# A change to a kernel

A Trainium2 kernel in raw Bass. Each change is traced through the code before it is run; then its result is given, and at the end why.

## The inputs

From the reference program:

~~~python
D_MODEL = 1024
BATCH = 1
SEQ = 512
DEPTH = 2
MEM_LEN = 256
D_MIX = D_MODEL
GLA_WIDTH = 3 * D_MIX // 8
GLA_HEADS = 4
GLA_DV = GLA_WIDTH // GLA_HEADS
GLA_DK = GLA_DV // 2
GLA_RANK = 16
GLA_TAU = 16.0
GLA_CHUNK = 64
DSA_WIDTH = 3 * D_MIX // 8
DSA_DH = 64
DSA_HEADS = DSA_WIDTH // DSA_DH
IDX_HEADS = 8
IDX_DIM = 64
TOPK_MAX = 256
Q_BLOCK = 128
CONV_CH = D_MIX - GLA_WIDTH - DSA_WIDTH
CONV_WIDTH = 31
NUM_BUCKETS = 32
MAX_DISTANCE = 128
X_HEADS = 4
X_DH = 64
N_GROUPS = 4
EXPERTS_PER_GROUP = 4
N_EXPERTS = N_GROUPS * EXPERTS_PER_GROUP
TOPK_EXPERTS = 2
D_EXPERT = 512
NORM_EPS = 1e-6
IN_SIZES = (GLA_HEADS * GLA_DK, GLA_HEADS * GLA_DK, GLA_WIDTH, GLA_RANK, GLA_WIDTH,
            DSA_WIDTH, DSA_WIDTH, DSA_WIDTH, IDX_HEADS * IDX_DIM, IDX_DIM, IDX_HEADS,
            2 * CONV_CH)
D_IN = sum(IN_SIZES)
kernel_name = "hybrid_gla_dsa_conformer_hmoe"
~~~

The reference program's inputs, by name, type and shape:

~~~text
x: float32 [1, 512, 1024]
mem: float32 [1, 256, 1024]
rel_bias: float32 [32, 6]
norm_mix: float32 [2, 1024]
w_in: float32 [2, 1024, 3416]
gla_wa2: float32 [2, 16, 192]
gla_ba: float32 [2, 192]
gla_onorm: float32 [2, 96]
dsa_qnorm: float32 [2, 64]
dsa_knorm: float32 [2, 64]
conv_w: float32 [2, 31, 256]
conv_b: float32 [2, 256]
conv_ln_g: float32 [2, 256]
conv_ln_b: float32 [2, 256]
w_out: float32 [2, 1024, 1024]
norm_x: float32 [2, 1024]
norm_mem: float32 [2, 1024]
w_cq: float32 [2, 1024, 256]
w_ckv: float32 [2, 1024, 512]
x_qnorm: float32 [2, 64]
x_knorm: float32 [2, 64]
w_co: float32 [2, 256, 1024]
norm_ffn: float32 [2, 1024]
w_rg: float32 [2, 1024, 4]
b_rg: float32 [2, 4]
w_re: float32 [2, 1024, 16]
b_re: float32 [2, 16]
w_gate: float32 [2, 16, 1024, 512]
w_up: float32 [2, 16, 1024, 512]
w_down: float32 [2, 16, 512, 1024]
~~~

## The kernel

This version passes the check below. Parts that the changes do not touch are left out, as marked.

~~~python
from contextlib import ExitStack
import concourse.bass as bass
from concourse import mybir
import numpy as np
F32 = mybir.dt.float32
I32 = mybir.dt.int32
U32 = mybir.dt.uint32
U8 = mybir.dt.uint8
F32R = mybir.dt.float32r
ALU = mybir.AluOpType
ACT = mybir.ActivationFunctionType
AX = mybir.AxisListType.X
P = 128
D, S, L, M = 1024, 512, 2, 256
KD = D // P
NT = S // P
GH, GK, GV, RANK = 4, 48, 96, 16
AH, AD = 6, 64
IH, ID = 8, 64
TOPK = S // 4
CC, CW = 256, 31
XH, XD = 4, 64
NB, MAXD = 32, 128
NG, EG, E, F = 4, 4, 16, 512
PAIRS = 2 * S
MAXB = E + (PAIRS - E) // P
MINB = E
NBC = MAXB + 1
EPS = 1e-6
SLOT = KD * 512
NSLOT = 3
# ... lines 32 to 40 left out
CHUNKS = [
# ... lines 42 to 51 left out
LOADED = [sum(w for _, _, w in c) for c in CHUNKS]
def host_constants():
# ... lines 54 to 56 left out
    before = (p < c).astype(np.float32)
# ... lines 58 to 62 left out
    onehot = (bucket[None, :] == np.arange(NB)[:, None]) & (dist >= 0)[None, :]
    onehot = onehot.astype(np.float32)
# ... lines 65 to 73 left out
    heads = [((P * a + p) // GV == (P * b + c) // GV).astype(np.float32) for a, b in HEAD_PAIRS]
    return cf, onehot, np.stack(masks, 1).reshape(P, -1).astype(np.uint8), np.concatenate(heads, 1)
GC = GH * GV // P
HEAD_PAIRS = [(a, b) for b in range(GC) for a in range(GC) if any(P * a < GV * (h + 1) and GV * h < P * (a + 1) and
                                                                  P * b < GV * (h + 1) and GV * h < P * (b + 1) for h in range(GH))]
PC = dict(gmix=0, gx=8, gmem=16, gffn=24, ba=32, dqn=35, dkn=36, clg=37, clb=39, cqn=41, ckn=42, cb=43, onorm=45)
NPC = 48
# ... lines 81 to 83 left out
        for name, src, n, w in (("gmix", "norm_mix", KD, P), ("gx", "norm_x", KD, P), ("gmem", "norm_mem", KD, P),
                                ("gffn", "norm_ffn", KD, P), ("clg", "conv_ln_g", 2, P),
                                ("clb", "conv_ln_b", 2, P), ("cb", "conv_b", 2, P)):
            cols[0:w, l, PC[name]:PC[name] + n] = np.asarray(inputs[src])[l].reshape(n, w).T
        for name, src in (("dqn", "dsa_qnorm"), ("dkn", "dsa_knorm"), ("cqn", "x_qnorm"), ("ckn", "x_knorm")):
# ... lines 89 to 98 left out
def program(nc, A, out):
    ctx = ExitStack()
    with ctx:
        def sb(name, shape, dt=F32):
            return ctx.enter_context(nc.sbuf_tensor(name, shape, dt))
        def sem(name):
            s = ctx.enter_context(nc.semaphore(name))
            sems.append(s)
            return s
        def view(t, off, *shape, rows=P):
            n = int(np.prod(shape))
            ap = t[0:rows, off:off + n]
            names = "abcd"[:len(shape)]
            if len(shape) > 1:
                ap = ap.rearrange(f"p ({' '.join(names)}) -> p {' '.join(names)}",
# ... lines 114 to 119 stand in the diff
        ones = sb("ones", [P, P])
        toep = sb("toep", [P, AH, 2 * P])
        bfar = sb("bfar", [P, AH])
# ... lines 123 to 136 left out
        before, iota = cf[:, 2 * P:3 * P], cf[:, 3 * P:4 * P]
# ... lines 138 to 142 left out
        psw = ctx.enter_context(nc.psum_tensor("ps", [P, 8 * 512], F32))
        ps = [psw[:, 512 * i:512 * i + 512] for i in range(8)]
        bline = nc.dram_tensor("bias_line", [AH * 384], F32, kind="Internal").ap()
# ... lines 146 to 171 stand in the diff
        s_hr = [sem(f"hrows_stored{i}") for i in range(NT)]
        mix_sems = list(sems)
        s_used, s_head, s_split = ([sem(f"{n}_{q}") for q in ("gate", "up", "down")]
                                   for n in ("products_done", "head_done", "rest_done"))
        s_raw = [[sem(f"raw_in_{q}{j}") for j in range(2)] for q in ("gate", "up", "down")]
# ... lines 177 to 189 left out
        def engine(eng, own):
            def do(ins, mark=None, wait=True):
                s = sN[mark] if mark else own
                count[s] = count.get(s, 0) + 1
                ins.then_inc(s, 1)
                if wait:
                    eng.wait_ge(s, count[s])
            return do
        def root(do, out, src, n, mark, wait=True):
            do(nc.scalar.activation(out, src, ACT.Sqrt, bias=epst[0:out.shape[0], :], scale=1.0 / n), mark, wait=wait)
        def inverse_roots(act, do, banks, n, summed, mark, rows=P, outs=None):
            for m, bank in enumerate(banks):
                act.wait_ge(sN[summed], m + 1)
                do(nc.scalar.activation(ps[bank][0:rows, :], ps[bank][0:rows, :], ACT.Ln, bias=epst[0:rows, :], scale=1.0 / n))
            for m, bank in enumerate(banks):
                out = outs[m][0:rows, :] if outs else ps[bank][0:rows, :]
                do(nc.scalar.activation(out, ps[bank][0:rows, :], ACT.Exp, scale=-0.5), mark, wait=False)
        place = [-(-nc.sbuf_base // 32) * 32]
        def lay(name, shape, dt=F32):
            t = nc.alloc_sbuf_tensor_at(name, shape, dt, offset=place[0])
            place[0] += 4 * int(np.prod(shape[1:]))
            return t
        slots_at = place[0]
# ... lines 213 to 218 stand in the diff
        sel = lay("sel", [P, NT, S])
        sq = lay("sq", [P, 2, S])
        rs = lay("rs", [P, 2, S])
        KINDS = (("w_gate", KD, F), ("w_up", KD, F), ("w_down", F // P, D))
        place[0] = slots_at + 3 * 4 * SLOT
        raw = [view(arena, i * SLOT, c, w) for i, (_, c, w) in enumerate(KINDS)]
        wh = [lay(f"head_{n}", [P, c, w], F32R) for n, c, w in KINDS]
        wl = [lay(f"rest_{n}", [P, c, w], F32R) for n, c, w in KINDS]
# ... lines 227 to 230 left out
        yb = lay("yb", [P, D])
        behind = place_of_sel + 4 * (3 * S + KD * LOADED[0])
# ... lines 233 to 238 stand in the diff
        line, onehot = view(arena, up + 3072, 384, rows=AH), view(arena, up + 3456, 384, rows=NB)
        def chunk_at(n):
            return view(arena, n % NSLOT * SLOT, KD, 512) if n else view(w_first, 0, KD, LOADED[0])
        def load_chunk(sp, l, n):
            w_in = A["w_in"][l:l + 1].rearrange("o (c p) n -> p (o c) n", p=P)
            for dst, col, width in CHUNKS[n]:
                sp.dma_start(chunk_at(n)[:, :, dst:dst + width], w_in[:, :, col:col + width]).then_inc(s_w[n % NSLOT], 16)
# ... lines 246 to 249 left out
        LOW, HIGH, LAST = 0, 1, 2
        SUMS = [(LOW, 0), (HIGH, 0), (LOW, 1), (HIGH, 1), (LAST, 0), (LOW, 2), (HIGH, 2), (LAST, 1), (LOW, 3), (HIGH, 3), (LAST, 2),
                (LAST, 3)]
        def summed(l, k, t):
            return len(SUMS) * l + SUMS.index((k, t)) + 1
# ... lines 255 to 257 left out
        def add_rows(dve, l, k, t):
            xt = x[:, t, :]
            if k == LAST:
                dve.wait_ge(sN["hot_out"], t + 1)
                dve.wait_ge(s_add, summed(l, HIGH, t))
                rows, g = psw[:, 512 * LAST_BANK(t):512 * LAST_BANK(t) + D], gates[:, t, 1:2]
            else:
# ... lines 265 to 267 left out
                rows, g = ya[k][t], early[:, t:t + 1] if k == HIGH else gates[:, t, 0:1]
# ... lines 269 to 275 left out
        def row_inverse(dve, do, t, mark=None):
            dve.wait_ge(sN["rows_root"], t + 1)
            do(nc.vector.reciprocal(small[:, 12 + t:13 + t], small[:, 4 + t:5 + t]), mark, wait=mark is None)
        def row_out(dve, do, l, t, q, mark):
            dve.wait_ge(sN["rows_tr"], 2 * t + q + 1)
            at = NPC * l + PC["gmix"] + 4 * q
# ... lines 282 to 294 left out
        for l in range(L):
            def pc(name, i=0, rows=P):
                at = NPC * l + PC[name] + i
                return vecs[0:rows, at:at + 1]
            def gains(name, c, n):
                at = NPC * l + PC[name] + c
                return vecs[:, at:at + n].unsqueeze(2).to_broadcast([P, n, P])
            convw, wa2 = taps[:, l, :, :], wa2s[:, l, :, :]
            wide = [rs[:, 0, :], rs[:, 1, :], sq[:, 0, :], sq[:, 1, :]]
            ik2 = sq[:, 1, :]
            gq, gk, b = (view(arena, up + 1024 * i, 2, S) for i in range(3))
            gv = view(arena, up + 3072, NT, GH * GV)
            gr = view(arena, up + 4608, GC, S)
            AT = view(arena, up + 6656, NT, GH, P)
            qexp, kdecT, kdec = view(arena, 0, 2, S), view(arena, 1024, NT - 1, 2, P), view(arena, 1792, 2, S)
# ... lines 310 to 316 left out
            one_head = view(arena, up + 8704 + 2 * (S + CW - 1) + 2 * S, len(HEAD_PAIRS), P)
# ... lines 318 to 320 left out
            dq, dk = view(scratch, 3072, 3, S), view(scratch, 4608, 3, S)
            dv = view(scratch, 6144, NT, AH * AD)
# ... lines 323 to 348 left out
            JOBS = [(0, 0, ID + RANK + IH, "T", "ik", 0)]
# ... lines 350 to 353 left out
            BEFORE_STEPS = len(JOBS)
            JOBS += [(6, P * i, P, "T", "ca", i) for i in range(2)] + [(6, CC + P * i, P, "T", "cg", i) for i in range(2)]
            JOBS += [(7, 0, GH * GV, "tok", "gv", i) for i in range(NT)]
            JOBS += [(None, 0, P, "kt", "kt", i) for i in range(2)]
            JOBS += [(8, 0, P, "T", "gr", 0)] + [(None, 0, P, "upd", "upd", c) for c in range(3)]
# ... lines 359 to 364 stand in the diff
                        ca=lambda i: cin[:, i, CW - 1:], cg=lambda i: csig[:, i, :], dq=lambda i: dq[:, i, :],
                        dk=lambda i: dk[:, i, :], dv=lambda i: dv[:, i, :], gq=lambda i: gq[:, i, :],
                        gk=lambda i: gk[:, i, :], gv=lambda i: gv[:, i, :], gr=lambda i: gr[:, i, :],
                        kt=lambda i: kdecT[:, :, i, :])
            AFTER_IDX = done("iq")
            STEPS = [(i, h) for i in range(NT) for h in range(AH)]
# ... lines 371 to 376 stand in the diff
            for n in range(BEFORE_STEPS, NJ):
                for c in range(KD if JOBS[n][0] is not None else 1):
# ... lines 379 to 405 left out
            with nc.Block() as block:
                @block.sync
                def _(sp):
                    if l:
                        sp.sem_clear(numbers(moe_sems))
                    else:
                        for t in range(NT):
                            sp.dma_start(x[:, t, :], A["x"][0, P * t:P * t + P, :]).then_inc(s_xt[t], 16)
                        for n in range(NSLOT):
                            load_chunk(sp, l, n)
# ... lines 416 to 422 stand in the diff
                        if n == NSLOT and l == 0:
                            sp.wait_ge(s_line, 2)
                            sp.dma_start(bline.rearrange("(h j) -> h j", j=384), line).then_inc(s_toep, 16)
                            sp.wait_ge(s_toep, 16)
                            sp.dma_start(skew[0:P * AH * 384].rearrange("(p i) -> p i", p=P),
                                         bass.AP(tensor=bline.tensor, offset=0, ap=[[0, P], [1, AH * 384]])).then_inc(s_toep, 16)
                            sp.wait_ge(s_toep, 32)
                            sp.dma_start(bfar[:, :], A["rel_bias"][NB - 1:NB, :].to_broadcast([P, AH]))\
                              .then_inc(s_toep, 16)
# ... lines 432 to 439 stand in the diff
                    sp.wait_ge(sN["proj_done"], done("o"))
                    sp.dma_start(view(arena, 0, GC, D), w[:, 0:GC, :]).then_inc(sN["wo_in"], 16)
                    sp.dma_start(wo[KD - 1], w[:, KD - 1, :]).then_inc(sN["wo_in"], 16)
                    sp.wait_ge(sN["proj_done"], NJ)
                    sp.dma_start(mem, A["mem"][0].rearrange("(n p) d -> p n d", p=P)).then_inc(sN["mem_in"], 16)
# ... lines 445 to 451 stand in the diff
                @block.tensor
                def _(pe):
                    if l == 0:
                        pe.wait_ge(s_const, 16)
                        for t in range(NT):
                            row_turned(pe, t)
# ... lines 458 to 463 stand in the diff
                        first = JOBS.index(next(j for j in JOBS if j[0] == chunk))
                        if n == first and 0 in chunks:
                            pe.wait_ge(s_w[k], 16 * sum(len(CHUNKS[c]) for c in range(k, chunk + 1, NSLOT)))
# ... lines 467 to 472 stand in the diff
                                                        start=(c == 0), stop=(c == KD - 1))
                            else:
                                last = nc.tensor.matmul(ps[n % 2][:, 0:width], hT[:, c, P * i:P * i + P],
                                                        w[:, c, col:col + width], start=(c == 0), stop=(c == KD - 1))
                        if KD - 1 in chunks:
                            last.then_inc(sN["proj_done"], 1)
# ... lines 479 to 485 stand in the diff
                    def update(n):
                        c = JOBS[n][5]
                        pe.wait_ge(sN["proj_out"], max(n - 1, done("kt"), done("gv")))
# ... lines 489 to 491 left out
                        last.then_inc(sN["proj_done"], 1)
                    def head_output(n):
# ... lines 494 to 500 stand in the diff
                            last = nc.tensor.matmul(o, gv[:, c, GV * h:GV * h + GV], AT[:, c, h, :], start=True, stop=(c == 0))
                            if c:
                                last = nc.tensor.matmul(o, st[:, c - 1, h // 2, GV * (h % 2):GV * (h % 2) + GV],
                                                        qexp[:, h // 2, P * c:P * c + P], start=False, stop=True)
                        last.then_inc(sN["proj_done"], 1)
                    def level_product(u):
# ... lines 507 to 518 left out
                        for c in range(NT):
                            for h in (e, e + 2):
                                r = pair_rows(h, GK)
                                at = 64 * (2 * c + h // 2)
# ... lines 523 to 589 left out
                    def work(n, c):
                        kind = JOBS[n][3]
# ... lines 592 to 624 left out
                    for j in range(GC):
                        pairs = [(n, a) for n, (a, to) in enumerate(HEAD_PAIRS) if to == j]
# ... lines 627 to 639 left out
                def _(act):
                    do = engine(act, ca_)
                    if l == 0:
                        act.dma_start(cf[:, :], A["cf"]).then_inc(s_const, 16)
                        act.dma_start(wa2s[:, :, :], A["wa2"].rearrange("r (l i c) -> r l i c", l=L, i=2)).then_inc(s_tables, 16)
                        act.wait_ge(s_ones, 3)
                        root_ready(act)
                        for t in range(NT):
                            act.wait_ge(s_xt[t], 16)
                            row_root(act, do, t)
# ... lines 650 to 657 stand in the diff
                            last.then_inc(sN["proj_out"], 1)
                            if i:
                                act.wait_ge(sN["proj_out"], n + 1)
                                do(nc.scalar.activation(wide[i - 1], mixg[:, i - 1, :], ACT.Square), "squares", wait=False)
                            return
                        if kind == "upd":
                            act.wait_ge(sN["at_zero"], 2)
                            src = ps[n % 2][:, 0:384].rearrange("p (i d) -> p i d", i=2)
                            for e in range(2):
                                at = (slice(64 * e, 64 * e + GK), slice(0, 2), slice(GV * e, GV * e + GV))
                                last = nc.scalar.activation(st[at[0], i, at[1], at[2]], src[at], ACT.Copy)
                            last.then_inc(sN["proj_out"], 1)
                            return
                        src = ps[n % 2][0:width, :] if kind == "T" else ps[n % 2][:, 0:384]
                        if kind == "kt":
                            src = src.rearrange("p (c d) -> p c d", d=P)
                        scale = GK ** -0.5 if name == "gq" else 1.0
                        nc.scalar.activation(DEST[name](i), src, ACT.Copy, scale=scale).then_inc(sN["proj_out"], 1)
# ... lines 676 to 681 stand in the diff
                        last = nc.scalar.activation(ik2[r:r + ID, :], ps[0][0:ID, :], ACT.Copy)
                    last.then_inc(sN["proj_out"], 1)
                    evacuate(done("ik"))
# ... lines 685 to 693 left out
                    for n, (i, h) in enumerate(DOTS):
                        act.wait_ge(sN["dots_done"], n + 1)
                        if n >= 4:
# ... lines 697 to 708 stand in the diff
                        e, by = (epsq, float(AD)) if n < 3 else (epst, 1.0)
                        do(nc.scalar.activation(ps[QK_SUMS[n]], ps[QK_SUMS[n]], ACT.Ln, bias=e[:, :], scale=by / AD))
                    evacuate(AFTER_IDX + 7)
                    for n in range(6):
                        do(nc.scalar.activation(ps[QK_SUMS[n]], ps[QK_SUMS[n]], ACT.Exp, scale=-0.5), "sums_root", wait=False)
# ... lines 714 to 773 left out
                def _(dve):
# ... lines 775 to 872 left out
                    def merge(u):
                        dve.wait_ge(sN["lev_mm"], u + 1)
                        dst = AT.rearrange("p c h t -> p (c h) t")
                        if u == 0:
                            dve.wait_ge(sN["at_zero"], 1)
                            src = ps[2][:, 0:NT * GH].unsqueeze(2).to_broadcast([P, NT * GH, P])
                            m = masks[:, NLEV, :].unsqueeze(1).to_broadcast([P, NT * GH, P])
                        else:
# ... lines 881 to 883 left out
                            src = ps[2].rearrange("p (g n w) -> p g n w", g=2 * NT, w=half)
                            m = masks[:, v, :].rearrange("p (n w) -> p n w", w=2 * half)[:, :, half:].unsqueeze(1).to_broadcast([P, 2 * NT, 64 // half, half])
                        do(nc.vector.copy_predicated(dst, m, src), "lev_cp")
                    def decay_to_end():
                        dve.wait_ge(sN["proj_out"], done("cg"))
                        bc = halves(b, P // 2)
# ... lines 890 to 905 stand in the diff
                        if n + 1 < NS:
                            masked(n + 1)
# ... lines 908 to 935 left out
                        dve.wait_ge(sN["gr_ready"], j + 1)
                        do(nc.vector.tensor_tensor(mixg[:, j, :], mixg[:, j, :], gr[:, j, :], ALU.mult), "odone")
# ... lines 938 to 944 stand in the diff
                        gp.wait_ge(sN["relu_used"], IH * (i + 1))
# ... lines 946 to 951 stand in the diff
                        gp.wait_ge(sN["lev_e"], v + 1)
                        d = halves(lev[v % 2], half)[:, :, :half]
                        do(nc.gpsimd.tensor_tensor(d, halves(gk, half)[:, :, :half], d, ALU.mult), "lev_k")
                    for n, (i, h) in enumerate(STEPS):
                        if n >= 2:
                            gp.wait_ge(sN["lg_out"], n - 1)
                        if h == 0:
                            gp.wait_ge(sN["sel_done"], i + 1)
# ... lines 960 to 962 left out
                            do(nc.gpsimd.tensor_scalar(bm[:, n % 2, 0:w0], sel[:, i, 0:w0], bfar[:, h:h + 1], None, ALU.add))
                        do(nc.gpsimd.tensor_tensor(bm[:, n % 2, w0:P * (i + 1)], sel[:, i, w0:P * (i + 1)],
# ... lines 965 to 970 stand in the diff
                        if n == STATES - 1:
                            gp.wait_ge(sN["proj_done"], done("kt"))
                            do(nc.gpsimd.memset(st, 0.0), "at_zero")
# ... lines 974 to 988 left out
            with nc.Block() as block:
# ... lines 990 to 1006 left out
                def _(pe):
# ... lines 1008 to 1034 left out
                    pe.wait_ge(sN["rows_hT"], halves_out(XM))
                    pe.wait_ge(sN["wckv_in"], 16)
                    for i in range(2):
                        for c in range(KD):
                            last = nc.tensor.matmul(ps[4][:, M * i:M * i + M], wckv[:, c, P * i:P * i + P], memT[:, c, :],
                                                    start=(c == 0), stop=(c == KD - 1))
# ... lines 1041 to 1049 stand in the diff
                    for i in range(2):
                        for c in range(KD):
                            last = nc.tensor.matmul(ps[2 + i], wcq[:, c, P * i:P * i + P], hT[:, c, :],
# ... lines 1053 to 1064 left out
                    def logits(t):
                        if t:
                            pe.wait_ge(sN["c_exp"], t)
# ... lines 1068 to 1080 left out
                    def values(t):
# ... lines 1082 to 1084 left out
                        for h in range(XH):
                            at = 2 * P * (t % 2) + P * (h // 2)
# ... lines 1087 to 1161 left out
                def _(act):
# ... lines 1163 to 1173 left out
                        act.wait_ge(sN["rows_tr"], 2 * (XM + t - 1))
                        squares(XM + t, x, t)
# ... lines 1176 to 1192 stand in the diff
                        act.wait_ge(sN["c_nm"], t + 1)
                        if t >= 2:
                            act.wait_ge(sN["c_pt"], t - 1)
# ... lines 1196 to 1199 left out
                        last.then_inc(sN["c_exp"], 1)
                    def turned(t):
                        act.wait_ge(sN["c_pt"], t + 1)
                        if t >= 2:
                            act.wait_ge(sN["c_pv"], t - 1)
                        do(nc.scalar.activation(cpT[t % 2].rearrange("p j h t -> p (j h t)"), psw[:, 6 * 512:8 * 512], ACT.Copy), "c_pto", wait=False)
# ... lines 1206 to 1243 left out
                def _(dve):
# ... lines 1245 to 1252 left out
                    def rows_out(m, t, bank, gain, dest):
                        for q in range(2):
                            dve.wait_ge(sN["rows_tr"], 2 * m + q + 1)
                            do(V.tensor_tensor(dest[:, 4 * q:4 * q + 4, P * t:P * t + P], ps[bank + q].rearrange("p (c t) -> p c t", t=P),
                                               gains(gain, 4 * q, 4), ALU.mult), "rows_hT")
                    for t in range(2):
# ... lines 1259 to 1264 stand in the diff
                            rows_out(MM + n - 1, n - 1, 4, "gmem", memT)
                        elif n == 3:
# ... lines 1267 to 1269 left out
                        if q:
                            rows_normed(XM + t, x, t)
# ... lines 1272 to 1278 stand in the diff
                        m = small[:, 20 + 4 * (t % 2):24 + 4 * (t % 2)]
                        do(V.reduce_max(m, psw[:, 4 * 512:6 * 512].rearrange("p (h m) -> p h m", m=M), AX))
                        do(V.tensor_scalar(m, m, -XD ** -0.5, None, ALU.mult), "c_nm")
                    def normalise(t):
                        dve.wait_ge(sN["c_exp"], t + 1)
                        do(V.reciprocal(small[:, 36:40], small[:, 28 + 4 * (t % 2):32 + 4 * (t % 2)]))
                        do(V.tensor_tensor(clg[t % 2], clg[t % 2], small[:, 36:40].unsqueeze(2).to_broadcast([P, XH, M]), ALU.mult), "c_norm")
# ... lines 1286 to 1408 left out
            with nc.Block() as block:
                @block.sync
                def _(sp):
                    def load(q, n, before):
                        e = sp.value_load(blki[0:1, bass.ds(n - 1, 1)], min_val=0, max_val=E - 1)
                        src = A[KINDS[q][0]][l:l + 1, bass.ds(e, 1)].rearrange("o e (c p) n -> p (o e c) n", p=P)
# ... lines 1415 to 1426 left out
                    src = A["w_down"][l:l + 1, bass.ds(e, 1)].rearrange("o e (c p) n -> p (o e c) n", p=P)
                    for j in range(2):
                        sp.wait_ge(*split(0, j, last))
                        sp.dma_start(last_raw[:, part(2, j), :], src[:, part(2, j), :]).then_inc(s_raw[0][j], 16)
                    if l + 1 < L:
                        load_chunk(sp, l + 1, 0)
                        sp.wait_ge(*split(1, 1, last))
                        sp.wait_ge(s_yg[2 * NT - 1], 16 * (l + 1))
# ... lines 1435 to 1440 stand in the diff
                            sp.dma_start(out[0, P * t:P * t + P, :], x[:, t, :]).then_inc(s_out, 16)
                        sp.wait_ge(s_out, 16 * NT)
                @block.gpsimd
                def _(gp):
# ... lines 1445 to 1447 left out
                    def rest(n):
                        gp.wait_ge(s_head[2], 2 * n)
# ... lines 1450 to 1452 left out
                    def rows(n):
                        gp.wait_ge(sN["x_free"], n - 1)
                        gp.nop(nofuse=True)
                        nc.gpsimd.tensor_copy(idx[:, :], slot_tok[:, bass.ds(n - 1, 1)]).then_inc(sN["idx"], 1)
                        gp.wait_ge(sN["idx"], n - 1)
# ... lines 1458 to 1571 left out
                def _(act):
# ... lines 1573 to 1580 left out
                    def rows_head(half, n, again=True):
                        act.wait_ge(sN["x_free" if half else "blk_tr"], n)
                        if again and not half:
                            act.wait_ge(s_used[1], n - 1)
                        for c in range(4 * half, 4 * half + 4):
                            last = nc.scalar.activation(xh[:, c, :], ps[4 + half][:, P * (c % 4):P * (c % 4) + P], ACT.Copy,
                                                        scale=pc("gffn", c))
                        last.then_inc(sN["blk_xh"], 1)
# ... lines 1589 to 1601 left out
                    def second_half(do, t):
                        act.wait_ge(sN["rows_tr"], 2 * t + 2)
                        at = NPC * (l + 1) + PC["gmix"]
                        for c in range(4, KD):
                            ins = nc.scalar.activation(hT[:, c, P * t:P * t + P], ps[5][:, P * (c - 4):P * (c - 4) + P], ACT.Copy,
                                                       scale=vecs[:, at + c:at + c + 1])
# ... lines 1608 to 1665 left out
                    def rows_rest(half, n):
                        dve.wait_ge(sN["blk_xh"], 2 * n - 1 + half)
                        for c in range(4 * half, 4 * half + 4):
                            last = nc.vector.scalar_tensor_tensor(xl[:, c, :], ps[4 + half][:, P * (c % 4):P * (c % 4) + P], pc("gffn", c),
                                                                  xh[:, c, :].bitcast(F32), ALU.mult, ALU.subtract)
                        last.then_inc(sN["blk_xl"], 1)
# ... lines 1672 to 1770 left out
    cf, onehot, cmask, heads = host_constants()
# ... lines 1772 to 1781 left out
~~~

## The check

Each version is built for the chip and then run in the instruction-level simulator with its race detector on. The run must end, and the outputs must be finite and agree with the reference within bounds. A version can fail by a data race, a semaphore race, a deadlock, NaN or inf, wrong values, a read of memory that it has not written, or a refusal by the build. The simulator fills memory that was never written with NaN and refuses most reads of bytes that still belong to an earlier tile.

## Change 1, to the kernel above

~~~diff
--- before.py
+++ after.py
@@ -114,6 +114,7 @@
                                   **{names[i]: shape[i] for i in range(1, len(shape))})
             return ap
         sems = []
+        x_at = -(-nc.sbuf_base // 32) * 32
         x = sb("x", [P, NT, D])
         cf = sb("cf", [P, 4 * P + NT + S + 2 + L * NPC + L * 2 * CW])
         cmask = sb("cmask", [P, (NLEV + 1) * P], U8)
@@ -146,26 +147,28 @@
         skew = nc.dram_tensor("skew", [P * AH * 384 + 384], F32, kind="Internal").ap()
         hrows = nc.dram_tensor("hrows", [S, D], F32, kind="Internal").ap()
         yrows = nc.dram_tensor("yrows", [MAXB * P, D], F32, kind="Internal").ap()
+        xrows = nc.dram_tensor("xrows", [S, D], F32, kind="Internal").ap()
         taps = vecs[:, L * NPC:].rearrange("p (l i j) -> p l i j", l=L, i=2)
         s_const, s_tables, s_line, s_toep, s_ones = (ctx.enter_context(nc.semaphore(n)) for n in (
             "constants_in", "tables_in", "line_done", "bias_moves", "ones_set"))
         s_xt = [ctx.enter_context(nc.semaphore(f"x_in{t}")) for t in range(NT)]
         s_add = ctx.enter_context(nc.semaphore("x_summed"))
         s_zero = ctx.enter_context(nc.semaphore("yrows_zeroed"))
+        s_kept = ctx.enter_context(nc.semaphore("x_kept"))
         s_ga = [ctx.enter_context(nc.semaphore(f"rows_gathered_layer{l}")) for l in range(L)]
         s_yg = [ctx.enter_context(nc.semaphore(f"y_gathered{n}")) for n in range(2 * NT)]
         s_out = ctx.enter_context(nc.semaphore("out_stored"))
         s_w = [sem(f"w_in_slot{i}") for i in range(NSLOT)]
         cv_, ca_, cp_ = sem("dve_chain"), sem("act_chain"), sem("pool_chain")
         sN = {n: sem(n) for n in (
-            "proj_done", "proj_out", "dots_done",
+            "proj_done", "proj_out", "dots_done", "heads_in", "rests_in",
             "relu_done", "relu_used", "causal_done", "conv_done", "sq_ready", "sum_done", "sums_root", "normed",
             "a_done", "sig_abs", "sig_ln", "b_ready", "lev_d", "lev_e", "lev_q", "lev_k", "lev_mm", "lev_cp", "at_zero",
-            "decays", "el_done", "qexp_done", "kdec_done", "state_done",
+            "decays", "el_done", "factors_done", "state_done",
             "osum", "roots", "odone", "conv_sums", "cen_done", "squares", "cnorm", "lg_done",
             "bm_done", "lg_out", "exp_done", "p_norm", "pt_done", "pt_out", "pv_done", "sel_done",
             "op_done", "x_mid", "rows_root", "rows_inv", "rows_xn", "rows_tr", "rows_hT", "rows_hA", "f_tr", "f_hT", "f_root", "f_inv", "f_xn", "cp_done",
-            "cp_out", "cn_sq", "cn_sum", "cn_root", "cn_done", "cl_done", "c_nm", "c_exp", "c_norm", "c_pt", "c_pto",
+            "cp_out", "cn_done", "cl_done", "c_nm", "c_exp", "c_norm", "c_pt", "c_pto",
             "c_pv", "c_o", "co_done", "x_cross", "r_done", "r_lin", "r_exp", "r_hot",
             "r_sums", "r_one", "slots_done", "mem_in", "wo_in", "wor_in", "cg_ready", "gr_ready",
             "wckv_in", "wc_in", "wr_in", "tile_out", "iw_t", "iw_out",)}
@@ -213,6 +216,7 @@
         arena = lay("arena", [P, 6 * SLOT])
         scratch = lay("scratch", [P, 7680])
         hT = lay("hT", [P, KD, S])
+        place_of_mixg = place[0]
         mixg = lay("mixg", [P, GH, S])
         mixr = lay("mixr", [P, 5, S])
         place_of_sel = place[0]
@@ -233,6 +237,12 @@
         hot_rows = nc.alloc_sbuf_tensor_at("hot_rows", [P, NT, P], F32, offset=behind)
         hot = nc.alloc_sbuf_tensor_at("hot", [P, NT, P], F32, offset=behind + 4 * NT * P)
         up = 3 * SLOT
+        SPLIT = [2, 3, 4, 5]
+        hT_head = nc.alloc_sbuf_tensor_at("hT_head", [P, KD, S], F32R, offset=x_at)
+        hT_rest = nc.alloc_sbuf_tensor_at("hT_rest", [P, KD, S], F32R, offset=slots_at + 4 * (up + 3072))
+        w_head = [nc.alloc_sbuf_tensor_at(f"w_head{i}", [P, KD, 512], F32R, offset=at)
+                  for i, at in enumerate((slots_at + 4 * (up + 7168), place_of_mixg))]
+        w_rest = [nc.alloc_sbuf_tensor_at(f"w_rest{i}", [P, KD, 512], F32R, offset=slots_at + 4 * SLOT * i) for i in range(NSLOT)]
         ya = [[view(arena, at + D * t, D) for t in range(NT)] for at in (2 * SLOT, up + SLOT)]
         last_raw, last_head, last_rest = (w[:, :, :].rearrange("p (c a) n -> p c (a n)", a=2) for w in (raw[0], wh[0], wl[0]))
         w_first = nc.alloc_sbuf_tensor_at("w_first", [P, KD * LOADED[0]], F32, offset=place_of_sel + 4 * 3 * S)
@@ -359,6 +369,10 @@
             JOBS += [(8, P, P, "T", "gr", 1)] + [(None, 0, GV, "o", "o", h) for h in range(2)]
             JOBS += [(8, 2 * P, P, "T", "gr", 2)] + [(None, 0, GV, "o", "o", h) for h in range(2, GH)]
             NJ = len(JOBS)
+            def k_of(chunk):
+                return chunk % NSLOT
+            def chunks_loaded(chunk):
+                return 16 * sum(len(CHUNKS[c]) for c in range(k_of(chunk), chunk + 1, NSLOT))
             def done(name):
                 return max(n for n, j in enumerate(JOBS) if j[4] == name) + 1
             DEST = dict(iq=lambda i: iq[:, i, :],
@@ -371,6 +385,7 @@
             NS = len(STEPS)
             DOTS = [(i, h) for i in range(NT) for h in range(IH)]
             QK_SUMS = [2, 3, 4, 5, 6, 7]
+            NORMS = len(QK_SUMS)
             LENGTH = dict(ca=0.87, cg=0.87, gr=0.87, gv=0.65, kt=0.6, upd=0.7, o=1.5)
             EARLY, EARLY_US, LAST_FILLED, FIRST_O = 4, 6.5, 22, 18
             parts, pace = [], 0.0
@@ -416,7 +431,6 @@
                         sp.dma_start(onehot, A["onehot"]).then_inc(s_tables, 16)
                         sp.dma_start(small[0:NB, 56:56 + AH], A["rel_bias"]).then_inc(s_tables, 16)
                         sp.dma_start(cmask[:, :], A["cmask"]).then_inc(s_tables, 16)
-                    sp.dma_start(one_head, A["heads"].rearrange("p (n c) -> p n c", c=P)).then_inc(sN["wor_in"], 16)
                     for n in range(NSLOT, len(CHUNKS)):
                         sp.wait_ge(sN["proj_done"], max(m for m, j in enumerate(JOBS) if j[0] == n - NSLOT) + 1)
                         load_chunk(sp, l, n)
@@ -432,8 +446,13 @@
                             sp.dma_start(toep[:, :, :], bass.AP(tensor=skew.tensor, offset=P - 1,
                                                                 ap=[[AH * 384 - 1, P], [384, AH], [1, 2 * P]])).then_inc(s_toep, 16)
                     if l == 0:
-                        sp.dma_start(yrows[(MINB - 1) * P:MAXB * P, :].rearrange("(p r) d -> p r d", p=P),
-                                     x[:, 0:1, :].to_broadcast([P, MAXB - MINB + 1, D])).then_inc(s_zero, 16)
+                        for at in range((MINB - 1) * P, MAXB * P, S):
+                            sp.dma_start(yrows[at:at + S, :], A["x"][0, :, :]).then_inc(s_zero, 16)
+                    sp.dma_start(one_head, A["heads"].rearrange("p (n c) -> p n c", c=P)).then_inc(sN["wor_in"], 16)
+                    sp.wait_ge(sN["proj_done"], BEFORE_STEPS)
+                    for t in range(NT):
+                        rows = xrows[P * t:P * t + P, :] if l else A["x"][0, P * t:P * t + P, :]
+                        sp.dma_start(x[:, t, :], rows).then_inc(s_xt[t], 16)
                     w = A["w_out"][bass.ds(l, 1)].rearrange("o (c p) n -> p (o c) n", p=P)
                     sp.wait_ge(sN["proj_done"], done("gv"))
                     sp.dma_start(view(arena, SLOT, 4, D), w[:, GC:GC + 4, :]).then_inc(sN["wor_in"], 16)
@@ -445,7 +464,7 @@
                     sp.wait_ge(sN["pv_done"], NS)
                     sp.dma_start(wckv, layer("w_ckv").rearrange("o (c p) n -> p (o c) n", p=P)).then_inc(sN["wckv_in"], 16)
                     if l == 0:
-                        sp.wait_ge(s_zero, 16)
+                        sp.wait_ge(s_zero, 32)
                     sp.wait_ge(sN["mem_in"], 16)
                     sp.wait_ge(sN["wo_in"], 32)
                     sp.wait_ge(sN["wckv_in"], 16)
@@ -458,6 +477,22 @@
                             idle_products(2)
                     pe.wait_ge(sN["rows_hT"], NT)
                     pe.wait_ge(sN["rows_hA"], NT)
+                    def split_project(n):
+                        chunk, col, width, kind, name, i = JOBS[n]
+                        m = SPLIT.index(chunk)
+                        pe.wait_ge(sN["heads_in"], m + 2)
+                        pe.wait_ge(sN["rests_in"], m + 2)
+                        wh, wl = w_head[m % 2], w_rest[k_of(chunk)]
+                        for c in range(KD):
+                            if kind == "T":
+                                o, at = ps[n % 2][0:width, :], slice(col, col + width)
+                                pairs = ((wh[:, c, at], hT_head[:, c, :]), (wl[:, c, at], hT_head[:, c, :]), (wh[:, c, at], hT_rest[:, c, :]))
+                            else:
+                                o, at, tile = ps[n % 2][:, 0:width], slice(col, col + width), slice(P * i, P * i + P)
+                                pairs = ((hT_head[:, c, tile], wh[:, c, at]), (hT_head[:, c, tile], wl[:, c, at]), (hT_rest[:, c, tile], wh[:, c, at]))
+                            for a, (lhs, rhs) in enumerate(pairs):
+                                last = nc.tensor.matmul(o, lhs, rhs, start=(c == 0 and a == 0), stop=(c == KD - 1 and a == 2))
+                        last.then_inc(sN["proj_done"], 1)
                     def project(n, chunks=range(KD)):
                         chunk, col, width, kind, name, i = JOBS[n]
                         k = chunk % NSLOT
@@ -467,6 +502,9 @@
                         if n >= 2 and 0 in chunks:
                             pe.wait_ge(sN["proj_out"], n - 1)
                         w = chunk_at(chunk)
+                        if chunk in SPLIT:
+                            split_project(n)
+                            return
                         for c in chunks:
                             if kind == "T":
                                 last = nc.tensor.matmul(ps[n % 2][0:width, :], w[:, c, col:col + width], hT[:, c, :],
@@ -479,7 +517,7 @@
                     def turn_keys(n):
                         i = JOBS[n][5]
                         pe.wait_ge(sN["proj_out"], n - 1)
-                        pe.wait_ge(sN["kdec_done"], 1)
+                        pe.wait_ge(sN["factors_done"], 1)
                         for c in range(NT - 1):
                             last = nc.tensor.transpose(ps[n % 2][:, P * c:P * c + P], kdec[:, i, P * c:P * c + P], ident)
                         last.then_inc(sN["proj_done"], 1)
@@ -494,7 +532,7 @@
                         h = JOBS[n][5]
                         pe.wait_ge(sN["proj_out"], n - 1)
                         pe.wait_ge(sN["state_done"], 1)
-                        pe.wait_ge(sN["qexp_done"], 1)
+                        pe.wait_ge(sN["factors_done"], 2)
                         pe.wait_ge(sN["lev_cp"], NP)
                         for c in range(NT):
                             o = ps[n % 2][0:GV, P * c:P * c + P]
@@ -650,8 +688,6 @@
                     def evacuate(n):
                         chunk, col, width, kind, name, i = JOBS[n]
                         act.wait_ge(sN["proj_done"], n + 1)
-                        if name == "gq" and i == 0:
-                            act.wait_ge(sN["at_zero"], 1)
                         if kind == "o":
                             for r, rows, c, at in head_rows(i):
                                 last = nc.scalar.activation(mixg[at:at + rows, c, :], ps[n % 2][r:r + rows, :], ACT.Copy)
@@ -676,6 +712,22 @@
                         if name == "cg" and i == 1:
                             act.wait_ge(sN["proj_out"], n + 1)
                             nc.scalar.activation(csig, csig, ACT.Sigmoid).then_inc(sN["cg_ready"], 1)
+                    def rows_head():
+                        act.wait_ge(sN["rows_hT"], NT)
+                        act.wait_ge(sN["rows_hA"], NT)
+                        if l:
+                            act.wait_ge(s_kept, 16 * NT)
+                        nc.scalar.activation(hT_head[:, :, :], hT[:, :, :], ACT.Copy).then_inc(sN["heads_in"], 1)
+                    def chunk_head(m):
+                        chunk, w = SPLIT[m], LOADED[SPLIT[m]]
+                        act.wait_ge(s_w[k_of(chunk)], chunks_loaded(chunk))
+                        if m == 1:
+                            act.wait_ge(sN["dots_done"], len(DOTS))
+                        if m >= 2:
+                            act.wait_ge(sN["proj_done"], done(("dq", "dk")[m - 2]))
+                        nc.scalar.activation(w_head[m % 2][:, :, 0:w], chunk_at(chunk)[:, :, 0:w], ACT.Copy).then_inc(sN["heads_in"], 1)
+                    rows_head()
+                    chunk_head(0)
                     act.wait_ge(sN["proj_done"], 1)
                     nc.scalar.activation(lrwT, ps[0][ID:ID + RANK + IH, :], ACT.Copy)
                     for r in range(0, P, ID):
@@ -697,12 +749,16 @@
                             act.wait_ge(sN["relu_used"], n - 3)
                         nc.scalar.activation(relu[:, n % 4, 0:P * (i + 1)], ps[4 + n % 4][:, 0:P * (i + 1)], ACT.Relu,
                                              scale=ID ** -0.5).then_inc(sN["relu_done"], 1)
+                    chunk_head(1)
                     for n in range(6):
                         evacuate(AFTER_IDX + n)
                         act.wait_ge(sN["proj_out"], AFTER_IDX + n + 1)
                         if n >= 2:
                             act.wait_ge(sN["sum_done"], n - 1)
                         do(nc.scalar.activation(sq[:, n % 2, :], (dq if n < 3 else dk)[:, n % 3, :], ACT.Square), "sq_ready", wait=False)
+                        if n == 2:
+                            chunk_head(2)
+                    chunk_head(3)
                     evacuate(AFTER_IDX + 6)
                     for n in range(6):
                         act.wait_ge(sN["sum_done"], n + 1)
@@ -890,16 +946,17 @@
                         do(nc.vector.tensor_tensor(halves(kdec, P // 2), bc, bc[:, :, P - 1:P].to_broadcast([P, 2 * NT, P]), ALU.subtract), "el_done")
                     def factors():
                         dve.wait_ge(sN["decays"], 1)
-                        do(nc.vector.tensor_tensor(kdec, gk, kdec, ALU.mult), "kdec_done")
+                        do(nc.vector.tensor_tensor(kdec, gk, kdec, ALU.mult), "factors_done")
                         dve.wait_ge(sN["decays"], 2)
                         do(nc.vector.tensor_copy(ebl[:, :, :], qexp.rearrange("p i (c t) -> p i c t", t=P)[:, :, :, P - 1]))
-                        do(nc.vector.tensor_tensor(qexp, gq, qexp, ALU.mult), "qexp_done")
+                        do(nc.vector.tensor_tensor(qexp, gq, qexp, ALU.mult), "factors_done")
                     def states():
                         dve.wait_ge(sN["proj_out"], done("upd"))
                         for c in range(1, 3):
                             for i in range(2):
                                 do(nc.vector.scalar_tensor_tensor(st[:, c, i, :], st[:, c - 1, i, :], ebl[:, i, c:c + 1], st[:, c, i, :], ALU.mult, ALU.add),
                                    "state_done" if c == 2 and i else None)
+                    dve.wait_ge(sN["proj_done"], done("dv"))
                     do(nc.vector.memset(cin[:, :, 0:CW - 1], 0.0))
                     masked(0)
                     for n in range(NS):
@@ -938,7 +995,17 @@
                 @block.gpsimd
                 def _(gp):
                     do = engine(gp, cp_)
-                    do(nc.gpsimd.memset(AT, 0.0), "at_zero")
+                    def rows_rest():
+                        gp.wait_ge(sN["heads_in"], 1)
+                        nc.gpsimd.tensor_tensor(hT_rest[:, :, :], hT[:, :, :], hT_head[:, :, :].bitcast(F32), ALU.subtract)\
+                          .then_inc(sN["rests_in"], 1)
+                    def chunk_rest(m):
+                        gp.wait_ge(sN["heads_in"], m + 2)
+                        k, w = k_of(SPLIT[m]), LOADED[SPLIT[m]]
+                        nc.gpsimd.tensor_tensor(w_rest[k][:, :, 0:w], chunk_at(SPLIT[m])[:, :, 0:w], w_head[m % 2][:, :, 0:w].bitcast(F32),
+                                                ALU.subtract).then_inc(sN["rests_in"], 1)
+                    rows_rest()
+                    chunk_rest(0)
                     if l == 0:
                         gp.wait_ge(s_toep, 64)
                     for i in range(NT):
@@ -946,6 +1013,8 @@
                         s = sel[:, i, P * i:P * i + P]
                         do(nc.gpsimd.affine_select(out=s, in_=s, pattern=[[-1, P]], compare_op=ALU.is_ge, fill=NEG, base=0,
                                                    channel_multiplier=1), "causal_done")
+                    for m in range(1, len(SPLIT)):
+                        chunk_rest(m)
                     def level_keys(v):
                         half = HALVES[v]
                         gp.wait_ge(sN["proj_out"], done("gk"))
@@ -965,6 +1034,7 @@
                                                    toep[:, h, 2 * P - P * near:2 * P], ALU.add), "bm_done")
                         if n == 1:
                             gp.wait_ge(sN["proj_out"], done("gk"))
+                            do(nc.gpsimd.memset(AT, 0.0), "at_zero")
                             do(nc.gpsimd.tensor_tensor(lev[1], gq, gk, ALU.mult), "lev_k")
                         if n >= 4 and n % 2 == 0 and (n - 4) // 2 < NLEV:
                             level_keys((n - 4) // 2)
@@ -1041,9 +1111,9 @@
                     last.then_inc(sN["cp_done"], 1)
                     rows_turned(XM + NT - 1, 6)
                     def head_sums(n):
-                        pe.wait_ge(sN["cn_sq"], n + 1)
+                        pe.wait_ge(sN["sq_ready"], NORMS + n + 1)
                         nc.tensor.matmul(ps[X_SUMS[n]], same_head, sq[:, n % 2, :], start=True, stop=True)\
-                          .then_inc(sN["cn_sum"], 1)
+                          .then_inc(sN["sum_done"], 1)
                     pe.wait_ge(sN["rows_hT"], halves_out(XM + NT))
                     pe.wait_ge(sN["wc_in"], 32)
                     pe.wait_ge(sN["x_mid"], len(HALF))
@@ -1176,17 +1246,17 @@
                     def head_squares(n, src):
                         act.wait_ge(sN["cp_done"], n + 1)
                         if n >= 2:
-                            act.wait_ge(sN["cn_sum"], n - 1)
-                        do(nc.scalar.activation(sq[:, n % 2, :], src, ACT.Square), "cn_sq", wait=False)
+                            act.wait_ge(sN["sum_done"], NORMS + n - 1)
+                        do(nc.scalar.activation(sq[:, n % 2, :], src, ACT.Square), "sq_ready", wait=False)
                     for n in range(3):
                         head_squares(n, ps[(4, 2, 3)[n]])
                     for n in range(3):
-                        act.wait_ge(sN["cn_sum"], n + 1)
+                        act.wait_ge(sN["sum_done"], NORMS + n + 1)
                         do(nc.scalar.activation(wide[n], ps[X_SUMS[n]], ACT.Ln, bias=epst[:, :], scale=1.0 / XD), wait=False)
                     lns = count[ca_]
                     for n in range(3):
                         act.wait_ge(ca_, lns - 2 + n)
-                        do(nc.scalar.activation(wide[n], wide[n], ACT.Exp, scale=-0.5), "cn_root", wait=False)
+                        do(nc.scalar.activation(wide[n], wide[n], ACT.Exp, scale=-0.5), "sums_root", wait=False)
                     act.wait_ge(sN["cp_done"], 4)
                     do(nc.scalar.activation(cv, ps[5].rearrange("p (i n) -> p i n", i=2), ACT.Copy), "cp_out", wait=False)
                     def exps(t):
@@ -1259,6 +1329,8 @@
                         rows_normed(MM + t, mem, t)
                     for n, (t, q) in enumerate(HALF):
                         dve.wait_ge(sN["op_done"], n + 1)
+                        if q == 0:
+                            dve.wait_ge(s_xt[t], 16 * (l + 2))
                         xt = x[:, t, 512 * q:512 * q + 512]
                         do(V.tensor_tensor(xt, xt, ps[OP_BANK(n)], ALU.add), "x_mid")
                         if n in (1, 2):
@@ -1272,7 +1344,7 @@
                     rows_out(XM + NT - 1, NT - 1, 6, "gx", hT)
                     for n in range(3):
                         src, dst = (ps[4], ckT.rearrange("p i m -> p (i m)")) if n == 0 else (ps[1 + n], cqT[:, n - 1, :])
-                        dve.wait_ge(sN["cn_root"], n + 1)
+                        dve.wait_ge(sN["sums_root"], NORMS + n + 1)
                         do(V.scalar_tensor_tensor(dst, src, pc("cqn" if n else "ckn"), wide[n], ALU.mult, ALU.mult), "cn_done")
                     def row_max(t):
                         dve.wait_ge(sN["cl_done"], t + 1)
@@ -1435,6 +1507,9 @@
                         load_chunk(sp, l + 1, 1)
                         sp.wait_ge(s_add, summed(l, LOW, NT - 1))
                         load_chunk(sp, l + 1, 2)
+                        for t in range(NT):
+                            sp.wait_ge(s_add, summed(l, LAST, t))
+                            sp.dma_start(xrows[P * t:P * t + P, :], x[:, t, :]).then_inc(s_kept, 16)
                     else:
                         for t in range(NT):
                             sp.wait_ge(s_add, summed(l, LAST, t))
~~~

### Trace

1. Hunks in order.
- 114: `x_at`, the byte offset of `x`.
- 146: DRAM `xrows`; `s_kept`, outside `sems`; `heads_in`, `rests_in`, `factors_done` added; four `cn_*` names and two done names dropped.
- 213/233: `hT_head` over `x`, `hT_rest` at arena float `up+3072`, `w_head` at `up+7168` and over `mixg`/`mixr`, `w_rest` in place over slots 0 to 2.
- 359/371: helpers, `NORMS = 6`.
- 416/432: `one_head` load moved behind the chunk loop; `yrows` filled from `A["x"]`; `x` reloaded.
- 445: `s_zero` wait is 32.
- 458/467: `split_project` for chunks 2 to 5.
- 479/494: `factors_done` waits.
- 650/676/697: Activation rounds heads; the `at_zero` wait before `gq` goes.
- 890: DVE waits for `done("dv")` before clearing `cin`.
- 938/946/965: Pool computes rests; memset of `AT` moves to step 1.
- 1041, 1176, 1259, 1272: cross-attention norm counts continue from 6; `s_xt` wait on `x`.
- 1435: `xrows` stored at the end of layer 0.

2. Overlay sizes. `x` has 4*1024 = 4096 floats per partition, and `hT_head` 8*512 = 4096, an exact fit. `hT_rest` covers up+3072 to up+7168. `w_head[0]` covers up+7168 to up+11264, and the arena ends at up+12288. `w_head[1]` needs 4096 floats; `mixg` plus `mixr` have 2048+2560 = 4608. Nothing goes out of bounds.

3. Is `x` lost under `hT_head`? In layer 0 the reload comes from `A["x"]`, after `sp.wait_ge(sN["proj_done"], BEFORE_STEPS)`. All products of chunks 2 to 5 are finished by then, and Pool's reads of `hT_head` precede `rests_in`, which those products wait for. In layer 1 the source is `xrows`, stored behind `s_add` for LAST; the overwriting activation waits `s_kept` at 64. `s_xt[t]` stands at 16, then 32, then 48, and `16 * (l + 2)` asks for 32 and 48. The counts agree.

4. `yrows`: (MINB-1)*P = 1920 and MAXB*P = 23*128 = 2944, so the loop runs at 1920 and 2432 with 512 rows each. Two DMAs give 32, which is the wait.

5. Legality of `split_project`: both operands are F32R in each pair, output width at most 512 in one bank, with start on the first of 24 products and stop on the last. Each head is written by an activation with an F32R output and each rest by a Pool subtract from SBUF. Nothing there touches PSUM from Pool.

6. Could Activation and PE block each other? `chunk_head(1)` waits for all 32 dots. PE can project only AFTER_IDX and AFTER_IDX+1 ahead of Activation's evacuations, because of `proj_out >= n - 1`. The wait on `done("dq")` for m = 2 puts `dq` in chunk 2, whose head and rest come first. No cycle is seen in the printed lines; PE's order of dots is left out.

7. `one_head` lies at up+8704+1084+1024 = up+10812 with 7*128 = 896 floats, so it meets `w_head[0]`. Its load now follows the last chunk load, which waits for the jobs of chunk 5, after every use of chunks 2 and 4. That ordering holds. `cin` at up+8704 is held back by `done("dv")`. `AT` at up+6656 to up+8704 meets both `hT_rest` and `w_head[0]`; its memset now follows `proj_out >= done("gk")`.

8. What else lives in `hT_rest`'s range at its first write? The unchanged line is `line, onehot = view(arena, up + 3072, 384, rows=AH), view(arena, up + 3456, 384, rows=NB)`. Both are views of the arena at floats up+3072 to up+3840, the first 768 floats of `hT_rest`, on partitions 0 to 5 and 0 to 31.

The last reader of `line` in layer 0 is `sp.dma_start(bline.rearrange("(h j) -> h j", j=384), line).then_inc(s_toep, 16)`. It is issued when n == NSLOT = 3, after `sp.wait_ge(sN["proj_done"], ...)` for the jobs of chunk 0, after `load_chunk(sp, 0, 3)`, and after `s_line` reaches 2.

The writer is Pool's first instruction: `gp.wait_ge(sN["heads_in"], 1)`, then `nc.gpsimd.tensor_tensor(hT_rest[:, :, :], ...)`. `heads_in` 1 comes from `rows_head`, which in layer 0 waits only `rows_hT >= 4` and `rows_hA >= 4`.

9. Is the DMA read ordered before the Pool write? PE waits for `rows_hT` and `rows_hA` at 4 before projecting, so `proj_done` of chunk 0 lies after the events that release `rows_head`. The DMA is issued after that `proj_done`. Hidden DVE or Activation code before `rows_hT` could not have waited for this DMA without a cycle. The Pool wait that would cover it, `gp.wait_ge(s_toep, 64)`, stands after `rows_rest()` and `chunk_rest(0)`. No such order exists.

10. Is the opposite order present? Chunk 0 is not in `SPLIT`, so its jobs do not wait for `rests_in`; `s_line` reports completion of the bias line. SP has no `rests_in` wait. The two accesses are unordered both ways. The Trainium skill's DMA page says semaphore waits happen on the issuing sequencer, and the overview says engines synchronize only through semaphores; no semaphore links these two. If Pool writes after `line` is filled and before SP's read, `bline` receives parts of the rest of hT and the relative bias is ruined as well. In layer 1 the views are not used.

11. Remaining places. In cross attention, `sq_ready` and `sum_done` continue from 6, as `NORMS + n + 1` asks, and `sums_root` had six increments; consistent. `factors_done` reaches 1 after `kdec` and 2 after `qexp`, both from DVE in order, so `>= 1` and `>= 2` are well defined. The place of `iq` and `relu` against `w_head[1]` is in left-out lines.

12. Weighing. The overlap of `hT_rest` with `line` is present on every schedule of layer 0, early in the run, between a Pool write and an SP DMA read, with no ordering path. Wrong bias values would be a later consequence. The forecast is that the race detector stops the run at this access.

Verdict before the run: it fails with a data race (chance of passing: 4 in 100).

### Result

The version failed with a data race.

~~~text
RaceCondition: Single-core race (core 0)
WRITE(hT_rest_73) without proper synchronization with prior op WRITE(arena_49) that updates tables_in to 32, but this WRITE only waited on tables_in >= 0. The prior op is SDMA packets on HWDGE queue of SP (qSPDynamicHW) engines 0,1,2,3,4,5,6,7,8,9,10,11,12,13,14,15 (#9 on engine 0).
Prior Instruction I-92 :  SP DMACopy out=[dt.float32@arena_49_set+15744:[[24576, 32], [1, 384]]] in=[dt.float32@in_onehot_set:[[384, 32], [1, 384]]] queue=qSPDynamicHW mode=Copy oob_is_err=True cce_op=AluOpType.bypass single_packet=False ant_dge_precooked=True  update:S[tables_in]+=16
Current Instruction I-2730 :  PL TensorTensor wait:S[heads_in]>=1 out=[dt.float32r@hT_rest_73_set:[[4096, 128], [1, 4096]]] in=[dt.float32@hT_51_set:[[4096, 128], [1, 4096]], dt.float32@hT_head_72_set:[[4096, 128], [1, 4096]]] op=AluOpType.subtract  update:S[rests_in]++1
~~~

## Trying a fix

Steps 8 to 10 found it: I-2730 writes `hT_rest`. The reported partner is the `onehot` load into the same bytes (15744 = 12288 + 3456), not step 9's read of `line`. The existing `gp.wait_ge(s_toep, 64)` belongs before `rows_rest()`; it covers both views.

~~~diff
--- before.py
+++ after.py
@@ -1005,8 +1005,8 @@
                         nc.gpsimd.tensor_tensor(w_rest[k][:, :, 0:w], chunk_at(SPLIT[m])[:, :, 0:w], w_head[m % 2][:, :, 0:w].bitcast(F32),
                                                 ALU.subtract).then_inc(sN["rests_in"], 1)
+                    if l == 0:
+                        gp.wait_ge(s_toep, 64)
                     rows_rest()
                     chunk_rest(0)
-                    if l == 0:
-                        gp.wait_ge(s_toep, 64)
                     for i in range(NT):
                         gp.wait_ge(sN["relu_used"], IH * (i + 1))
~~~

`s_toep` reaches 64 after SP saw `s_line` at 2 and the read of `line` completed, so Pool's write follows both views' uses. The four increments need chunk 0's products, which wait for no rest. A deadlock would need the bias line's left-out product to stand behind a split product on the Tensor engine; that is unlikely. A second overlap in left-out views, such as `relu` under `w_head[1]`, remains the larger risk. Chance of passing: 66 in 100.

The patched version passed the check.

The pass confirms that Pool's write now follows both views' uses, and that the feared deadlock and `relu` overlap do not show; the patched version was not run on a chip. The try guessed there at left-out lines, and its "would need" is too narrow: a left-out writer of `line` that waits for a split product could also have caused a deadlock. The moved wait cures the fault. In layer 0 the rests of hT and chunk 2 now wait for all four bias moves, of which only the first reads `line`. Moving the two views to a range that nothing else writes before SP's read of `line` is done would also mend it.

## Why change 1 failed

A DMA's write and a later engine write of the same bytes need an order between them. Pool's write waited only for `heads_in` 1, which, as the message shows, did not cover the `onehot` load that takes `tables_in` to 32. The Trainium skill's DMA page adds that only the full completion count shows that a load has landed.

Before the change, the next printed user of these bytes was `gv`. Its chunk 7 is loaded only after SP has waited for `s_line` 2 and `s_toep` 16, so its writes came after the views were done with. `s_line`'s own wait on the tables is left out, so for `onehot` both this order and the patch's rest on unprinted lines; the pass bears out the patch's.

On a chip. The same exposure is there: a late `onehot` would overwrite the rest of hT, and an early Pool write would spoil the bias tables (not run).

The trace in hindsight. Step 8 decided it by finding both views under `hT_rest`, and step 9 rightly found Pool's write too early. Step 12's "between a Pool write and an SP DMA read" is not the reported pair, which is two writes. Steps 9 and 10 tested only the read of `line`, never the load that fills `onehot`. The read is a second exposure that the message does not name; the moved wait closes both.

Step 1's "four `cn_*` names" is false: three go, `cn_sq`, `cn_sum` and `cn_root`. Step 6 rested on PE's left-out order, and step 7's place for `cin` on a left-out definition. The patched version's pass settles both doubts for the simulator only.

To carry over. When a new buffer is laid over an arena, list every view into the range, including setup tables. For a view used before the new buffer, check that its fill, by DMA or by an engine, and its last read are ordered before the new buffer's first write, by a direct wait or through a chain of waits. For a view used later, check that its first write is ordered after the new buffer's last use.
